# A change to a kernel

A Trainium2 kernel in Tile. Each change is traced through the code before it is run; then its result is given, and at the end why.

## The inputs

From the reference program:

~~~python
D_MODEL = 1024
BATCH = 1
SEQ = 1024
DEPTH = 1
N_MIXERS = 4
MIX_WIDTH = 256
HEAD_DIM = 64
N_HEADS = 4
NORM_EPS = 1e-6
NEG_INF = -1e30
GDN_CONV = 4
GDN_CHUNK = 64
SG_CHUNK = 128
SG_GROUPS = 4
SG_GROUP_DIM = MIX_WIDTH // SG_GROUPS
RWKV_DECAY_RANK = 64
RWKV_A_RANK = 64
RWKV_GN_EPS = 64e-5
RW_WIDTH = 3 * MIX_WIDTH + RWKV_DECAY_RANK + RWKV_A_RANK
NSA_KV_DIM = HEAD_DIM
NSA_CMP_LEN = 32
NSA_CMP_STRIDE = 16
NSA_CMP_RATIO = NSA_CMP_LEN // NSA_CMP_STRIDE
NSA_CMP_HIDDEN = 64
NSA_SEL_BLOCK = 64
NSA_N_SEL = 8
NSA_FORCE_BONUS = 1e4
NSA_WINDOW = 256
NSA_Q_BLOCK = 128
NSA_SEL_Q_BLOCK = 64
IN_SPLITS = (
    3 * MIX_WIDTH,
    N_HEADS,
    N_HEADS,
    MIX_WIDTH,
    MIX_WIDTH,
    MIX_WIDTH,
    MIX_WIDTH,
    RW_WIDTH,
    MIX_WIDTH,
    MIX_WIDTH,
    6 * NSA_KV_DIM,
    3 * N_HEADS,
    MIX_WIDTH,
    N_MIXERS * D_MODEL,
)
IN_OFFSETS = tuple(sum(IN_SPLITS[: i + 1]) for i in range(len(IN_SPLITS) - 1))
D_IN = sum(IN_SPLITS)
~~~

The reference program's inputs, by name, type and shape:

~~~text
x: float32 [1, 1024, 1024]
norm_gain: float32 [1, 1024]
w_in: float32 [1, 1024, 7956]
gdn_conv: float32 [1, 4, 768]
gdn_a_log: float32 [1, 4]
gdn_dt_bias: float32 [1, 4]
gdn_norm: float32 [1, 64]
sg_ln_gain: float32 [1, 256]
sg_ln_bias: float32 [1, 256]
sg_w_s: float32 [1, 4, 128, 128]
sg_b_s: float32 [1, 4, 128]
rw_mu: float32 [1, 896]
rw_w_up: float32 [1, 64, 256]
rw_w0: float32 [1, 256]
rw_a_up: float32 [1, 64, 256]
rw_a0: float32 [1, 256]
rw_k_k: float32 [1, 256]
rw_k_a: float32 [1, 256]
rw_r_k: float32 [1, 4, 64]
rw_gn_gain: float32 [1, 256]
rw_gn_bias: float32 [1, 256]
nsa_cmp_pos: float32 [1, 2, 32, 64]
nsa_cmp_w1: float32 [1, 2, 2048, 64]
nsa_cmp_w2: float32 [1, 2, 64, 64]
w_branch: float32 [1, 4, 256, 1024]
w_out: float32 [1, 1024, 1024]
final_gain: float32 [1024]
~~~

## The kernel

This version passes the check below. Parts that the changes do not touch are left out, as marked.

~~~python
import math
from contextlib import ExitStack
import numpy as np
import concourse.bacc as bacc
import concourse.bass as bass
import concourse.tile as tile
from concourse import mybir
from concourse.bass_utils import run_bass_kernel_spmd
F32 = mybir.dt.float32
F32R = mybir.dt.float32r
AF = mybir.ActivationFunctionType
OP = mybir.AluOpType
AX = mybir.AxisListType
PSUM = bass.MemoryType.PSUM
DRAM = bass.MemoryType.DRAM
T = 1024
D = 1024
KT = 8
KAPPA = math.exp(-0.5)
class Ctx:
    pass
def col_minus_row(G, t):
    G.nc.gpsimd.iota(t, pattern=[[1, 128]], base=0, channel_multiplier=-1, allow_small_or_imprecise_dtypes=True)
def setup(tc, ctx):
    G = Ctx()
    G.tc, G.nc, G.ctx = tc, tc.nc, ctx
    nc = tc.nc
    G.const = ctx.enter_context(tc.tile_pool(name="const", bufs=1))
    G.ps = ctx.enter_context(tc.tile_pool(name="ps", bufs=1, space=PSUM))
    G.dram = ctx.enter_context(tc.tile_pool(name="dr", bufs=1, space=DRAM))
    c = G.const
    G.ident = c.tile([128, 128], F32, name="ident")
    col_minus_row(G, G.ident)
    nc.vector.tensor_scalar(G.ident, G.ident, 0.0, None, op0=OP.is_equal)
    G.mk = c.tile([128, 4, 32], F32, name="mk")
    rel32 = G.mk[:, 0]
    for h in range(4):
        nc.gpsimd.iota(rel32[32 * h:32 * h + 32], pattern=[[1, 32]], base=0, channel_multiplier=-1,
                       allow_small_or_imprecise_dtypes=True)
    for b in range(3, -1, -1):
        nc.vector.tensor_scalar(G.mk[:, b], rel32, 0.0, None, op0=OP.is_gt if b < 2 else OP.is_ge)
    G.maskS, G.maskI = G.mk[:, 0], G.mk[:, 2]
    inv0 = c.tile([128, 8, 32], F32, name="inv0")
    for g in range(4):
        nc.gpsimd.iota(inv0[32 * g:32 * g + 32], pattern=[[-4, 8], [1, 32]], base=-g, channel_multiplier=0,
                       allow_small_or_imprecise_dtypes=True)
    nc.vector.tensor_scalar(inv0, inv0, 0.0, None, op0=OP.is_equal)
    G.inv0 = inv0
    G.mhalf = c.tile([128, 16], F32, name="mhalf")
    nc.vector.memset(G.mhalf, -0.5)
    G.phalf = c.tile([128, 8], F32, name="phalf")
    nc.scalar.activation(G.phalf, G.mhalf[:, 0:8], AF.Copy, scale=-1.0)
    G.blk = c.tile([128, 128], F32, name="blk")
    nc.vector.memset(G.blk, 0.0)
    for s in range(2):
        nc.vector.memset(G.blk[64 * s:64 * s + 64, 64 * s:64 * s + 64], 1.0)
    return G
def bank(G, name="m", bufs=2):
    return G.ps.tile([128, 512], F32, name=name, bufs=bufs)
def sbank(G):
    return bank(G, "sc", 3)
def pl(ap):
    return ap.rearrange("p (h i) -> p h i", h=2)
def unit_lower_inverse(G, pool, src, xt):
    nc = G.nc
    L = pool.tile([128, 32, 32], F32, name="invL")
    for c in range(4):
        nc.sync.dma_start(L[32 * c:32 * c + 32], src)
    X = pool.tile([128, 8, 32], F32, name="invX")
    nc.scalar.copy(X, G.inv0)
    pr = pool.tile([128, 16, 32], F32, name="invP")
# ... lines 72 to 76 left out
    for c in range(30, -1, -2):
        m, r0 = 32 - c, c // 4
        halves = [slice(r0, (r0 + 8) // 2), slice((r0 + 8) // 2, 8)] if r0 < 7 else [slice(7, 8)]
        for rs in halves:
            d = [128, rs.stop - rs.start, 2, m]
# ... lines 82 to 88 left out
    for r in range(4):
        for h in range(4):
# ... lines 91 to 93 left out
            if h % 2:
                nc.scalar.copy(d, a)
            else:
                nc.vector.tensor_copy(d, a)
def to_channels(G, yo):
    pt = sbank(G)
    ptv = pt.rearrange("q (m t) -> q m t", m=4)
    for m in range(4):
        G.nc.tensor.transpose(ptv[:, m], yo[:, 2 * m:2 * m + 2, :].rearrange("q n e -> q (n e)"), G.ident)
    return pt, pt.rearrange("q (m p h i) -> q h p m i", m=4, p=2, h=2)
def rwkv(G, src, zs, y, up, cols):
    tc, nc = G.tc, G.nc
    with tc.tile_pool(name="rw", bufs=1, reuse_waits="tile") as P:
        prm = P.tile([128, 21], F32, name="rwp")
        nc.sync.dma_start(prm, cols)
        upt = P.tile([128, 256], F32, name="upt")
        nc.sync.dma_start(upt, up)
        mu, kk_, rk_ = prm[:, 0:7], prm[:, 11:13], prm[:, 15:17]
        omu = P.tile([128, 7], F32, name="omu")
        nc.vector.tensor_scalar(omu, mu, -1.0, 1.0, op0=OP.mult, op1=OP.add)
        hw = P.tile([128, 4], F32, name="hw")
        nc.vector.tensor_scalar(hw, prm[:, 7:11], 0.5, None, op0=OP.mult)
        ka = P.tile([128, 2, 2], F32, name="ka")
        nc.vector.tensor_scalar(ka[:, 0], prm[:, 13:15], 0.5, None, op0=OP.mult)
        nc.vector.tensor_scalar(ka[:, 1], prm[:, 13:15], -0.5, 1.0, op0=OP.mult, op1=OP.add)
        smask = P.tile([128, 256], F32, name="smask")
        nc.vector.memset(smask, 1.0)
        nc.vector.memset(smask[:, 0::32], 0.0)
        mk2 = P.tile([128, 8, 32], F32, name="mk2")
# ... lines 123 to 125 left out
        AR = [P.tile([128, 8, 2, 2, 64], F32, name=f"AR{i}") for i in range(2)]
        BK = [P.tile([128, 8, 4, 64], F32, name=f"BK{i}") for i in range(2)]
        XT = [P.tile([128, 8, 128], F32, name=f"XT{i}") for i in range(2)]
        for t in AR[:1] + BK[:1] + XT[:1] + AR[1:] + BK[1:] + XT[1:]:
            nc.gpsimd.memset(t, 0.0)
        S = P.tile([128, 2, 64], F32, name="S", bufs=3)
        nc.vector.memset(S, 0.0)
        vtok = G.dram.tile([T, 256], F32, name="rw_vtok")
        lsc = G.dram.tile([128, 32, 32], F32, name="rw_lsc")
        for q in range(4):
            t0 = 256 * q
            raw = P.tile([128, 7, 257], F32, name="raw")
            if q == 0:
                nc.vector.memset(raw[:, :, 0:1], 0.0)
            src_t = src.rearrange("s p t -> p s t")
            if q == 0:
                nc.sync.dma_start(raw[:, :, 1:], src_t[:, :, 0:256])
            else:
                nc.sync.dma_start(raw, src_t[:, :, t0 - 1:t0 + 256])
            xs = P.tile([128, 7, 256], F32, name="xs")
            for s in (6, 2, 3, 0, 1, 4, 5):
                nc.scalar.activation(xs[:, s], raw[:, s, 1:257], AF.Copy, scale=omu[:, s:s + 1])
                nc.vector.scalar_tensor_tensor(xs[:, s], raw[:, s, 0:256], mu[:, s:s + 1], xs[:, s],
                                               op0=OP.mult, op1=OP.add)
            r, k, v = xs[:, 0:2], xs[:, 2:4], xs[:, 4:6]
            tw = P.tile([64, 256], F32, name="vt")
            nc.scalar.activation(tw, xs[0:64, 6], AF.Tanh)
            pw = bank(G)
            pa = bank(G)
            for p in range(2):
                nc.tensor.matmul(pw[:, 256 * p:256 * p + 256], upt[0:64, 128 * p:128 * p + 128], tw,
                                 start=True, stop=True)
                nc.tensor.matmul(pa[:, 256 * p:256 * p + 256], upt[64:128, 128 * p:128 * p + 128],
                                 xs[64:128, 6], start=True, stop=True)
            sg = P.tile([128, 2, 256], F32, name="sg")
            ta = P.tile([128, 2, 256], F32, name="ta")
            for p in range(2):
                nc.scalar.activation(sg[:, p], pw[:, 256 * p:256 * p + 256], AF.Tanh, scale=0.5,
                                     bias=hw[:, p:p + 1])
                nc.scalar.activation(ta[:, p], pa[:, 256 * p:256 * p + 256], AF.Tanh, scale=0.5,
                                     bias=hw[:, 2 + p:3 + p])
            nc.vector.tensor_scalar(sg, sg, 1.0, 0.5, op0=OP.add, op1=OP.mult)
            E2 = P.tile([128, 2, 256], F32, name="E2")
            for p in range(2):
                nc.vector.tensor_tensor_scan(E2[:, p], smask, sg[:, p], 0.0, op0=OP.mult, op1=OP.add)
            E0 = P.tile([128, 2, 256], F32, name="E0")
            E1 = P.tile([128, 2, 256], F32, name="E1")
            nc.vector.tensor_sub(E0, E2, sg)
            nc.scalar.activation(E0, E0, AF.Exp, scale=-KAPPA)
            nc.scalar.activation(E1, E2, AF.Exp, scale=-KAPPA)
            nc.scalar.activation(E2, E2, AF.Exp, scale=KAPPA)
            gdec = P.tile([128, 2, 8], F32, name="gdec", bufs=2)
            nc.vector.tensor_copy(gdec, E1[:, :, 31::32])
            kr = P.tile([128, 2, 256], F32, name="kr")
            k2 = P.tile([128, 2, 256], F32, name="k2")
            r2 = P.tile([128, 2, 256], F32, name="sg")
# ... lines 182 to 189 left out
            sq = P.tile([128, 2, 256], F32, name="sqab")
# ... lines 191 to 197 left out
            rc = P.tile([128, 8], F32, name="rc")
# ... lines 199 to 210 left out
            bv = P.tile([128, 2, 256], F32, name="bv", bufs=2)
# ... lines 212 to 218 left out
            for h in range(2):
                hs = slice(64 * h, 64 * h + 64)
                def bd(ap):
                    return ap[hs].rearrange("q n p c -> q p n c")[:, :, :, 32 * h:32 * h + 32]
                def cv(t):
                    return t[hs].rearrange("q p (n i) -> q p n i", i=32)
# ... lines 225 to 228 left out
            sv = P.tile([128, 8, 2, 64], F32, name="sv", bufs=2)
            for p in range(2):
                nc.gpsimd.memset(sv[64 * p:64 * p + 64, :, p], 0.0)
            for b in range(2):
# ... lines 233 to 235 left out
                vt = P.tile([128, 256], F32, name="vt")
# ... lines 237 to 242 left out
            BA = P.tile([128, 8, 2, 128], F32, name="BA", bufs=2)
# ... lines 244 to 258 left out
            O = P.tile([128, 8, 64], F32, name="O")
            def outputs(n, S, ar=ar, BA=BA, sv=sv, O=O):
                po = sbank(G)
                pov = po[:, :128]
                nc.tensor.matmul(pov, ar[:, n, 1].rearrange("q p c -> q (p c)"), S.rearrange("q p e -> q (p e)"), start=True, stop=False)
                last = nc.tensor.matmul(pov, BA[:, n, 1], sv[:, n].rearrange("q p e -> q (p e)"),
                                        start=False, stop=True)
                for p in range(2):
                    hs = slice(64 * p, 64 * p + 64)
                    nc.scalar.copy(O[hs, n], po[hs, hs])
                return last
            for n in range(8):
# ... lines 271 to 273 left out
                S2 = P.tile([128, 2, 64], F32, name="S", bufs=3)
                if n % 2 == 0:
# ... lines 276 to 280 left out
                    TBK = P.tile([128, 4, 128], F32, name="TBK", bufs=2)
# ... lines 282 to 290 left out
                R = P.tile([128, 64], F32, name="R", bufs=2)
# ... lines 292 to 300 left out
                Su = P.tile([128, 2, 64], F32, name="Sg", bufs=2)
# ... lines 302 to 305 left out
            st = P.tile([128, 3, 8], F32, name="st")
# ... lines 307 to 309 left out
            sqo = P.tile([128, 8, 64], F32, name="sqo")
            nc.scalar.activation(sqo, O, AF.Square)
            nc.vector.tensor_reduce(st[:, 1], sqo, axis=AX.X, op=OP.add)
            nc.vector.tensor_scalar(st[:, 1], st[:, 1], 1.0 / 64, 64e-5, op0=OP.mult, op1=OP.add)
            nc.gpsimd.tensor_tensor(st[:, 1], st[:, 1], G.mhalf[:, 0:8], op=OP.pow)
            nc.vector.tensor_mul(sqo, O, st[:, 1, :, None].to_broadcast([128, 8, 64]))
            def finish(t0=t0, o=sqo, bv=bv):
                pt, src_ = to_channels(G, o)
                zt = P.tile([128, 2, 256], F32, name="zt")
                nc.sync.dma_start(zt, zs.rearrange("p q t -> q p t")[:, :, t0:t0 + 256])
                for n2 in range(2):
                    for h in range(2):
                        for p in range(2):
                            hs = slice(64 * h, 64 * h + 64)
                            d = bv[hs, p].rearrange("q (m n i) -> q n m i", m=4, n=2)[:, n2]
                            nc.vector.scalar_tensor_tensor(d, src_[64 * n2:64 * n2 + 64, h, p], prm[hs, 17 + p:18 + p], d,
# ... lines 326 to 329 left out
def gdn(G, src, small, zs, y, conv, hp, gnw):
    tc, nc = G.tc, G.nc
    with tc.tile_pool(name="gd", bufs=1, reuse_waits="tile") as P:
        cw = P.tile([128, 6, 4], F32, name="cw")
        nc.sync.dma_start(cw, conv)
        hpt = P.tile([128, 2], F32, name="hpt")
        nc.sync.dma_start(hpt, hp)
        gw = P.tile([128, 1], F32, name="gw")
        nc.sync.dma_start(gw, gnw)
        nc.vector.tensor_scalar(gw, gw, 0.25, None, op0=OP.mult)
        KQ = [P.tile([128, 8, 2, 2, 64], F32, name=f"KQ{i}") for i in range(2)]
        XT = [P.tile([128, 8, 128], F32, name=f"gXT{i}") for i in range(2)]
        SA = [P.tile([128, 128], F32, name=f"gSA{i}") for i in range(2)]
        trib = P.tile([128, 4, 32], F32, name="trib")
        onb = P.tile([128, 4, 32], F32, name="onb")
        hb = P.tile([128, 2, 2, 64], F32, name="hb")
        for t in [trib, onb, hb] + KQ + XT + SA:
            nc.gpsimd.memset(t, 0.0)
        for h in range(4):
            hs = slice(32 * h, 32 * h + 32)
            nc.vector.tensor_copy(trib[hs, h], G.maskI[hs])
            nc.vector.memset(onb[hs, h], 1.0)
            nc.vector.memset(hb[hs, h // 2, h % 2], 1.0)
        ab = P.tile([128, 2, 32], F32, name="abp")
# ... lines 354 to 357 left out
        w_ = [P.tile([128, 32], F32, name=f"w{i}") for i in range(6)]
        xa, ax, e, z, z2, acc = w_
        nc.vector.tensor_scalar(xa, ab[:, 0], hpt[:, 1:2], None, op0=OP.add)
        nc.vector.scalar_tensor_tensor(ax, xa, -1.0, xa, op0=OP.mult, op1=OP.max)
        nc.scalar.activation(e, ax, AF.Exp, scale=-1.0)
        nc.vector.tensor_scalar(z, e, 2.0, None, op0=OP.add)
        nc.vector.reciprocal(z, z)
# ... lines 365 to 372 left out
        ea = P.tile([128, 1], F32, name="ea")
        nc.scalar.activation(ea, hpt[:, 0:1], AF.Exp)
        nc.vector.tensor_scalar(acc, acc, ea, -1.0, op0=OP.mult, op1=OP.mult)
        beta = P.tile([128, 32], F32, name="beta")
        nc.scalar.activation(beta, ab[:, 1], AF.Tanh, scale=0.5)
        nc.vector.tensor_scalar(beta, beta, 1.0, 0.5, op0=OP.add, op1=OP.mult)
        pg = bank(G)
# ... lines 380 to 384 left out
        gc = P.tile([128, 32], F32, name="gc")
        nc.vector.tensor_copy(gc, pg[:, 0:32])
        ko = P.tile([128, 32], F32, name="ko")
        nc.vector.tensor_sub(ko, pg[:, 32:64], gc)
        nc.scalar.activation(ko, ko, AF.Exp)
        egc = P.tile([128, 2, 32], F32, name="egc")
        nc.scalar.activation(egc[:, 0], gc, AF.Exp)
        nc.vector.tensor_scalar(egc[:, 1], egc[:, 0], -1.0, None, op0=OP.mult)
        gl = P.tile([128, 2, 32], F32, name="gl")
        nc.scalar.activation(gl, pg[:, 64:128].rearrange("q (p n) -> q p n", p=2), AF.Exp)
        DI = P.tile([128, 32, 32], F32, name="DI")
        DS = P.tile([128, 32, 32], F32, name="DS")
        eye = P.tile([128, 32], F32, name="eye")
# ... lines 398 to 405 left out
        ng = P.tile([128, 32], F32, name="ng")
        nc.vector.tensor_scalar(ng, G.maskI, 1.0, 1e30, op0=OP.subtract, op1=OP.mult)
# ... lines 408 to 411 left out
        S = P.tile([128, 2, 64], F32, name="gS", bufs=3)
        nc.vector.memset(S, 0.0)
        vtok = G.dram.tile([T, 256], F32, name="gd_vtok")
        lsc = G.dram.tile([128, 32, 32], F32, name="gd_lsc")
        slots = []
        for q in range(4):
            t0 = 256 * q
            c0 = 8 * q
            raw = P.tile([128, 6, 259], F32, name="graw")
            if q == 0:
                nc.vector.memset(raw[:, :, 0:3], 0.0)
            src_t = src.rearrange("s p t -> p s t")
            if q == 0:
                nc.sync.dma_start(raw[:, :, 3:], src_t[:, :, 0:256])
            else:
                nc.sync.dma_start(raw, src_t[:, :, t0 - 3:t0 + 256])
            cv_ = P.tile([128, 6, 256], F32, name="cvt")
# ... lines 429 to 433 left out
            th = P.tile([128, 6, 256], F32, name="gth")
# ... lines 435 to 441 left out
                    def cvw(t):
                        return t[hs, s0:s0 + 2].rearrange("q p (n i) -> q p n i", i=32)
# ... lines 444 to 447 left out
            rp = P.tile([128, 2, 8], F32, name="grp", bufs=2)
            TB = P.tile([128, 8, 128], F32, name="gTB", bufs=2)
            jk = P.tile([128, 128], F32, name="gjk")
# ... lines 451 to 463 left out
            cn = P.tile([128, 2, 8], F32, name="gcn", bufs=2)
# ... lines 465 to 467 left out
            hf = P.tile([128, 8], F32, name="ghf")
            slots.append(nc.gpsimd.tensor_tensor(hf, rp[:, 1], G.phalf, op=OP.pow))
            DL = P.tile([128, 8, 32], F32, name="DL")
            nc.vector.tensor_mul(DL, DS[:, c0:c0 + 8], cn[:, 1, :, None].to_broadcast([128, 8, 32]))
            for b in range(2):
# ... lines 473 to 476 left out
                vt = P.tile([128, 256], F32, name="gvt", bufs=2)
                nc.scalar.copy(vt, pv[:, :256])
                nc.sync.dma_start(vtok[t0 + 128 * b:t0 + 128 * b + 128], vt)
            V = P.tile([128, 8, 64], F32, name="gV", bufs=2)
# ... lines 481 to 484 left out
            KK = P.tile([128, 8, 3, 64], F32, name="gKK", bufs=2)
# ... lines 486 to 504 left out
            O = P.tile([128, 8, 64], F32, name="gO", bufs=2)
            def outputs(n, S, sa, kq=kq, KK=KK, O=O, c0=c0):
                pq = sbank(G)
                nc.tensor.matmul(pq[:, 0:128], kq[:, n, 1].rearrange("q p c -> q (p c)"),
                                 S.rearrange("q p e -> q (p e)"), start=True, stop=True)
                last = nc.tensor.matmul(pq[:, 128:256], KK[:, n, 1:3].rearrange("q w c -> q (w c)"), sa,
                                        start=True, stop=True)
                O1 = P.tile([128, 128], F32, name="gO1", bufs=2)
                nc.scalar.activation(O1, pq[:, 0:128], AF.Copy, scale=egc[:, 0, c0 + n:c0 + n + 1])
                for p in range(2):
                    hs = slice(64 * p, 64 * p + 64)
                    nc.vector.tensor_add(O[hs, n], pq[hs, 128 + 64 * p:192 + 64 * p], O1[hs, hs])
                return last
            for n in range(8):
# ... lines 519 to 522 left out
                S2 = P.tile([128, 2, 64], F32, name="gS", bufs=3)
# ... lines 524 to 529 left out
                Sg = P.tile([128, 2, 64], F32, name="gSg", bufs=2)
                for p in range(2):
                    nc.scalar.activation(Sg[:, p], S[:, p], AF.Copy, scale=gl[:, p, nn:nn + 1])
                R = P.tile([128, 2, 64], F32, name="gR", bufs=2)
# ... lines 534 to 545 left out
            sqo = P.tile([128, 8, 64], F32, name="gsqo")
            nc.scalar.activation(sqo, O, AF.Square)
            st = P.tile([128, 3, 8], F32, name="gst")
# ... lines 549 to 553 left out
            def finish(t0=t0, O=O):
                pt, src_ = to_channels(G, O)
                yc = P.tile([128, 2, 256], F32, name="ycg")
                zt = P.tile([128, 2, 256], F32, name="ztg")
                nc.sync.dma_start(zt, zs.rearrange("p q t -> q p t")[:, :, t0:t0 + 256])
                for n2 in range(2):
                    for h in range(2):
                        dst = yc[64 * h:64 * h + 64].rearrange("q p (m n i) -> q n p m i", m=4, n=2)[:, n2]
                        nc.scalar.copy(dst, src_[64 * n2:64 * n2 + 64, h])
                nc.vector.scalar_tensor_tensor(yc, yc, gw, zt, op0=OP.mult, op1=OP.mult)
                nc.sync.dma_start(y.rearrange("p q t -> q p t")[:, :, t0:t0 + 256], yc)
        finish()
    return slots
def gelu2(nc, x, t, engine_mul):
    nc.scalar.activation(t, x, AF.Square)
    nc.vector.tensor_scalar(t, t, 0.044715, 1.0, op0=OP.mult, op1=OP.add)
    engine_mul(t, t, x)
    nc.scalar.activation(t, t, AF.Tanh, scale=math.sqrt(2.0 / math.pi))
    nc.vector.scalar_tensor_tensor(x, t, 1.0, x, op0=OP.add, op1=OP.mult)
def gmlp(G, src, zs, y, ws, bs, lg, lb):
    tc, nc = G.tc, G.nc
    with tc.tile_pool(name="gm", bufs=1, reuse_waits="tile") as P:
        w = P.tile([128, 4, 128], F32, name="gmw")
        nc.sync.dma_start(w, ws)
        b = P.tile([128, 2, 128], F32, name="gmb")
        nc.sync.dma_start(b, bs)
        lt = P.tile([128, 2], F32, name="gmg")
        nc.sync.dma_start(lt, lg)
        l = P.tile([128, 4, 64], F32, name="gml")
        nc.sync.dma_start(l, lb)
        tril = P.tile([128, 128], F32, name="tril")
# ... lines 585 to 592 left out
        def front(half):
            t0 = 512 * half
            x = P.tile([128, 4, 512], F32, name="gmx", bufs=2)
            for a in (2, 3, 0, 1):
                nc.sync.dma_start(x[:, a], src[a][:, t0:t0 + 512])
            t = P.tile([128, 4, 512], F32, name="gmt")
            z = P.tile([128, 2, 512], F32, name="gmz", bufs=2)
# ... lines 600 to 602 left out
            vt = P.tile([128, 4, 4, 64], F32, name="gmv", bufs=2)
            st = P.tile([128, 2, 16], F32, name="gms", bufs=2)
            for n2 in range(2):
# ... lines 606 to 616 left out
                sq = P.tile([128, 8, 64], F32, name="gmq")
                nc.scalar.activation(sq, o, AF.Square)
                dve = nc.vector.tensor_reduce(st[:, 1, 8 * n2:8 * n2 + 8], sq, axis=AX.X, op=OP.add)
            nc.vector.tensor_scalar(st[:, 1], st[:, 1], 1.0 / 64, 4e-5, op0=OP.mult, op1=OP.add)
            nc.gpsimd.tensor_tensor(st[:, 1], st[:, 1], G.mhalf, op=OP.pow)
            gelu2(nc, x[:, 0:2], t[:, 0:2], nc.gpsimd.tensor_mul)
            dve = nc.vector.scalar_tensor_tensor(z, x[:, 0:2], 0.125, z, op0=OP.mult, op1=OP.mult)
            return pe, dve, z, vt, st
        def back(half, z, vt, st):
# ... lines 626 to 630 left out
            yt = P.tile([128, 2, 512], F32, name="gmy")
# ... lines 632 to 649 left out
NEG = -float(2 ** 100)
def nsa(G, early, slots, q, kv, small, zs, y, pos, w1, w2):
    tc, nc = G.tc, G.nc
    from_h = [2.0 ** (-8.0 * (h + 1) / 4) for h in range(4)]
    with tc.tile_pool(name="ns", bufs=1, reuse_waits="tile") as P0:
        P = P0
        KA = {}
        KB = {}
        VS = {}
        for s in (1, 2):
            KA[s] = P.tile([128, T], F32R, name=f"KA{s}")
            KB[s] = P.tile([128, T], F32R, name=f"KB{s}")
            VS[s] = P.tile([128, 8, 128], F32R, name=f"VS{s}")
        KA[0] = P.tile([128, 64], F32R, name="KA0")
        KB[0] = P.tile([128, 64], F32R, name="KB0")
        VC = P.tile([128, 2, 128], F32R, name="VC")
        QA = [P.tile([128, 4, 128], F32R, name=f"QA{i}") for i in range(2)]
        QB = [P.tile([128, 4, 128], F32R, name=f"QB{i}") for i in range(2)]
        i0, i1 = G.ident[64:96, 64:65], G.ident[64:96, 65:66]
        sl = early.tile([128, 4, 2], F32, name="nsl")
# ... lines 670 to 672 left out
        post = early.tile([128, T], F32, name="npos")
# ... lines 674 to 676 left out
        cm = early.tile([128, 8, 64], F32, name="ncm")
# ... lines 678 to 680 left out
        cv0 = early.tile([128, 64], F32, name="ncv")
# ... lines 682 to 684 left out
        fm = early.tile([128, 8, 16], F32, name="nfm")
        fn_ = early.tile([128, 8, 16], F32, name="nfn")
# ... lines 687 to 694 left out
        dg = early.tile([128, 128], F32, name="ndg")
        with tc.issue_after(slots[2].ins):
            col_minus_row(G, dg)
        fw = early.tile([128, 128], F32, name="nfw")
        nc.vector.tensor_scalar(fw, dg, 0.0, NEG, op0=OP.is_le, op1=OP.mult)
        nc.vector.tensor_scalar(dg, dg, 0.0, NEG, op0=OP.is_gt, op1=OP.mult)
        with tc.tile_pool(name="nt", bufs=1, reuse_waits="tile") as TP:
            kvt = TP.tile([128, 3, T], F32, name="kvt")
            for a in range(3):
                nc.sync.dma_start(kvt[:, a], kv[a])
            w1t = TP.tile([128, 32, 64], F32, name="w1t")
            nc.sync.dma_start(w1t, w1)
            w2t = TP.tile([128, 64], F32, name="w2t")
            nc.sync.dma_start(w2t, w2)
            pt_ = TP.tile([128, 32], F32, name="pt_")
            nc.sync.dma_start(pt_, pos)
            xp = TP.tile([128, 32, 64], F32, name="xp")
            nc.gpsimd.memset(xp[:, :, 63:64], 0.0)
            xv = kvt[:, 0].rearrange("q (n m) -> q m n", m=16)
            for a in range(2):
                for c in (0, 8):
                    ms = slice(16 * a + c, 16 * a + c + 8)
                    nc.vector.tensor_add(xp[:, ms, 0:63], xv[:, c:c + 8, a:a + 63],
                                         pt_[:, ms, None].to_broadcast([128, 8, 63]))
            ph = bank(G)
            for m in range(32):
                for s in range(2):
                    rs = slice(64 * s, 64 * s + 64)
                    nc.tensor.matmul(ph[rs, 0:64], w1t[rs, m], xp[rs, m], start=(m == 0), stop=(m == 31))
            hid = TP.tile([128, 64], F32, name="hid")
            ht = TP.tile([128, 64], F32, name="ht")
# ... lines 726 to 732 left out
            kc = TP.tile([64, 64], F32, name="kc")
            nc.vector.tensor_copy(kc, pk[0:64, 0:64])
            vc = TP.tile([64, 64], F32, name="vc")
            nc.vector.tensor_copy(vc, pv[0:64, 0:64])
            vz = TP.tile([128, 128], F32, name="vz")
# ... lines 738 to 742 left out
            nc.scalar.copy(VC[64:128, 1], VC[0:64, 0].bitcast(F32))
            for s, src in ((0, kc), (1, kvt[0:64, 1]), (2, kvt[0:64, 2])):
                a, b = KA[s], KB[s]
                nc.scalar.copy(a[0:64], src)
                nc.scalar.copy(b[64:128], a[0:64].bitcast(F32))
                nc.vector.tensor_sub(b[0:64], src, a[0:64].bitcast(F32))
            n64 = early.tile([128, 64], F32, name="n64")
            nc.gpsimd.iota(n64[64:96], pattern=[[16, 64]], base=31, channel_multiplier=0,
# ... lines 751 to 754 left out
            bs = early.tile([128, 2], F32, name="bs")
            nc.gpsimd.iota(bs[96:128], pattern=[[64, 2]], base=0, channel_multiplier=64,
                           allow_small_or_imprecise_dtypes=True)
            e2 = TP.tile([128, T], F32, name="e2")
# ... lines 759 to 769 left out
            gr = TP.tile([12, T], F32, name="gr")
# ... lines 771 to 774 left out
            gt = P.tile([128, 8, 4, 3], F32, name="ngt")
            nc.scalar.activation(gt.rearrange("q a b c -> q (a b c)"), pg[:, 0:96], AF.Tanh, scale=0.5)
            nc.vector.tensor_scalar(gt, gt, 1.0, 0.5, op0=OP.add, op1=OP.mult)
        with tc.tile_pool(name="nm", bufs=1, reuse_waits="tile") as P:
            def scores(po, h, K, s, c0, n, qa, qb):
                nc.tensor.matmul(po, qa[0:K, h], KA[s][0:K, c0:c0 + n], start=True, stop=False)
                nc.tensor.matmul(po, qb[:, h], KB[s][:, c0:c0 + n], start=False, stop=True)
            def stage_a(i):
                qs = slice(128 * i, 128 * i + 128)
                qa, qb = QA[i % 2], QB[i % 2]
                q4 = P.tile([64, 4, 128], F32, name="q4", bufs=2)
                for p in range(2):
                    nc.sync.dma_start(q4[:, 2 * p:2 * p + 2], q[p][:, qs].rearrange("(h d) t -> d h t", h=2))
                nc.scalar.activation(qa[0:64], q4, AF.Copy, scale=0.125)
                nc.vector.scalar_tensor_tensor(qb[64:128], q4, 0.125, qa[0:64].bitcast(F32),
                                               op0=OP.mult, op1=OP.subtract)
                nc.scalar.copy(qb[0:64], qa[0:64].bitcast(F32))
                for h in range(4):
                    nc.vector.tensor_scalar(qa[64:96, h], post[64:96, qs], sl[64:96, h, 1:2], sl[64:96, h, 0:1],
                                            op0=OP.mult, op1=OP.add)
                pc = bank(G)
                pcv = pc[:, 0:256].rearrange("q (h n) -> q h n", h=4)
                for h in range(4):
                    scores(pcv[:, h], h, 96, 0, 0, 64, qa, qb)
                ec = P.tile([128, 4, 64], F32, name="ec", bufs=2)
                nc.vector.tensor_add(ec, pcv, cm[:, i, None, :].to_broadcast([128, 4, 64]))
                mx = P.tile([128, 4, 4], F32, name="mx", bufs=2)
# ... lines 802 to 811 left out
                s1 = P.tile([128, 64], F32, name="s1", bufs=2)
                nc.vector.tensor_reduce(s1, ec.rearrange("q h n -> q n h"), axis=AX.X, op=OP.add)
                im = P.tile([128, 2, 16], F32, name="im", bufs=2)
# ... lines 815 to 820 left out
                m8 = P.tile([128, 8], F32, name="m8", bufs=2)
# ... lines 822 to 832 left out
                ch = P.tile([128, 2, 256], F32R, name="ch", bufs=2)
# ... lines 834 to 836 left out
            def stage_b(i, qs, qa, qb, ch):
                pieces = []
                for s, k0 in ((2, max(0, i - 2)), (1, 0)):
                    nk = 128 * (i + 1 - k0)
                    groups = [(c, min(512, nk - c)) for c in range(0, nk, 512)]
                    Pt = [P.tile([128, 4, 512], F32, name="P", bufs=3) for _ in groups]
                    ss = P.tile([128, 3, 4], F32, name="ss", bufs=2)
                    m2 = P.tile([128, 4, 2], F32, name="m2", bufs=2)
                    for h in range(4):
                        pp = []
                        for gi, (c, n) in enumerate(groups):
                            pz = sbank(G)
                            scores(pz[:, :n], h, 112 if s == 1 else 96, s, 128 * k0 + c, n, qa, qb)
                            if c + n == nk:
                                nc.vector.tensor_add(pz[:, n - 128:n], pz[:, n - 128:n], dg)
                            if s == 2 and i >= 2:
                                nc.vector.tensor_add(pz[:, 0:128], pz[:, 0:128], fw)
                            nc.vector.tensor_reduce(m2[:, h, gi:gi + 1], pz[:, :n], axis=AX.X, op=OP.max, negate=True)
                            pp.append(pz)
                        if len(groups) > 1:
                            nc.vector.tensor_tensor(m2[:, h, 0:1], m2[:, h, 0:1], m2[:, h, 1:2], op=OP.min)
# ... lines 858 to 864 left out
                    for gi, (c, n) in enumerate(groups):
# ... lines 866 to 868 left out
                        for kk in range(n // 128):
                            pieces.append((s, k0 + c // 128 + kk, Pt[gi], kk))
                return pieces
            def stage_c(i, qs, ch, pieces):
                po = bank(G, "acc", 1)
                pend = []
                def products(idx, s, kt, hi, lo):
                    nc.tensor.matmul(po, VS[s][:, kt], hi, start=(idx == 0), stop=False)
                    nc.tensor.matmul(po, VS[s][:, kt], lo, start=False, stop=(idx == len(pieces) - 1))
                    if idx == 0:
                        pov = po.rearrange("q (p h t) -> q h p t", p=2, h=2)
                        for w in range(2):
                            for h in range(2):
                                nc.tensor.matmul(pov[:, h], VC[:, h], ch[:, w].rearrange("q (p t) -> q p t", p=2),
                                                 start=False, stop=False)
                for idx, (s, kt, Pt, kk) in enumerate(pieces):
                    pt = bank(G) if idx % 2 else sbank(G)
                    for h in range(4):
                        tr = nc.tensor.transpose(pt[:, 128 * h:128 * h + 128], Pt[:, h, 128 * kk:128 * kk + 128],
                                                 G.ident)
                    hi = P.tile([128, 512], F32R, name="phi", bufs=3)
                    lo = P.tile([128, 512], F32R, name="plo", bufs=3)
                    nc.scalar.copy(hi, pt)
                    nc.vector.tensor_sub(lo, pt, hi.bitcast(F32))
                    pend.append((idx, s, kt, hi, lo))
                    if idx >= 1:
                        with tc.issue_after(tr.ins):
                            products(*pend.pop(0))
                while pend:
                    products(*pend.pop(0))
                ot = P.tile([64, 512], F32, name="ot", bufs=2)
                nc.scalar.copy(ot, po[64:128])
                yt = P.tile([128, 2, 128], F32, name="yt", bufs=2)
# ... lines 902 to 905 left out
                zt = P.tile([128, 2, 128], F32, name="ztn", bufs=2)
# ... lines 907 to 911 left out
            A = stage_a(0)
            for i in range(8):
                pieces = stage_b(i, *A)
                cur = A
                if i < 7:
                    A = stage_a(i + 1)
                stage_c(i, cur[0], cur[3], pieces)
def body(tc, xT, x, w, wsm, rw_up, rw_cols, gd_conv, gd_hp, gd_gw, gm_ws, gm_bs, gm_lg, gm_lb,
         ns_pos, ns_w1, ns_w2, wb, wo, gains, fgain, out):
    nc = tc.nc
    with ExitStack() as ctx:
        G = setup(tc, ctx)
        hpool = ctx.enter_context(tc.tile_pool(name="h", bufs=1))
        sp = ctx.enter_context(tc.tile_pool(name="stream", bufs=1))
        gn = G.const.tile([128, 8], F32, name="gains")
        nc.sync.dma_start(gn, gains)
        one = G.const.tile([128, 1], F32, name="one")
        nc.vector.memset(one, 1.0)
        hh = hpool.tile([128, 8, T], F32R, name="hh")
        hl = hpool.tile([128, 8, T], F32R, name="hl")
        def load_w(src, k0, n):
            wt = sp.tile([128, 4, 128], F32, name="wt", bufs=3)
            nc.sync.dma_start(wt[:, :, :n], src[:, k0:k0 + 4])
            return wt
        def split_w(wt, eng=nc.gpsimd, pool=sp, bufs=3):
            wh = pool.tile([128, 4, 128], F32R, name="wh", bufs=bufs)
            nc.scalar.copy(wh, wt)
            wl = pool.tile([128, 4, 128], F32R, name="wl", bufs=bufs)
            eng.tensor_sub(wl, wt, wh.bitcast(F32))
            return wh, wl
        def col_tile(c, evac):
            parts = []
            for kh in range(2):
                wt = load_w(w[c], 4 * kh, 128)
                with tc.high_priority():
                    parts.append(split_w(wt, nc.vector))
            for th in range(2):
                sl = slice(512 * th, 512 * th + 512)
                p = bank(G, "st", 2)
                for k in range(8):
# ... lines 952 to 957 left out
        def stage():
            return sp.tile([128, 512], F32, name="stg", bufs=4)
        def park(dst):
            def f(p, sl):
                s = stage()
                nc.scalar.copy(s, p)
                nc.scalar.dma_start(dst[:, sl], s)
            return f
        def park_silu(dst):
            def f(p, sl):
                t = stage()
                nc.scalar.activation(t, p, AF.Tanh, scale=0.5)
                s = stage()
                nc.scalar.copy(s, p)
                nc.vector.scalar_tensor_tensor(s, t, 1.0, s, op0=OP.add, op1=OP.mult)
                nc.scalar.dma_start(dst[:, sl], s)
            return f
        def park_gate(dst):
            def f(p, sl):
                t = stage()
                nc.scalar.activation(t, p, AF.Tanh, scale=0.5)
                nc.scalar.dma_start(dst[:, sl], t)
            return f
        def dtiles(name, n):
            return [G.dram.tile([128, T], F32, name=f"{name}{i}") for i in range(n)]
        Y = [G.dram.tile([2, 128, T], F32, name=f"y{i}_") for i in range(4)]
        Z = [G.dram.tile([2, 128, T], F32, name=f"z{i}_") for i in range(4)]
        rwd = G.dram.tile([7, 128, T], F32, name="rwd")
        gdd = G.dram.tile([6, 128, T], F32, name="gdd")
        gmd = dtiles("gmd", 4)
        nqd = dtiles("nqd", 2)
        nkd = dtiles("nkd", 3)
        gate = dtiles("gate", 32)
        smd = G.dram.tile([20, T], F32, name="smd")
        first = (6, 2, 3)
        with tc.tile_pool(name="xp", bufs=1) as XP:
            banks = [[bank(G, tag, n) for _ in range(2)] for tag, n in (("st", 2), ("m", 2), ("sc", 3))]
            def load_x(pc, a):
                if a == 0:
                    xs[pc] = XP.tile([128, 8, 256], F32, name="xt", bufs=3)
                ks = slice(4 * a, 4 * a + 4)
                nc.sync.dma_start(xs[pc][:, ks], xT.rearrange("k p t -> p k t")[:, ks, 256 * pc:256 * pc + 256])
            def stats(pc):
                xt = xs[pc]
                s2 = XP.tile([128, 8, 256], F32, name="xsq", bufs=2)
                for a in range(2):
                    ks = slice(4 * a, 4 * a + 4)
                    nc.scalar.activation(s2[:, ks], xt[:, ks], AF.Square)
                    nc.vector.tensor_add(s2[:, 4 * a:4 * a + 2], s2[:, 4 * a:4 * a + 2], s2[:, 4 * a + 2:4 * a + 4])
                nc.vector.tensor_add(s2[:, 0:2], s2[:, 0:2], s2[:, 4:6])
                pss = bank(G, "sc", 3) if pc == 2 else bank(G, "acc", 1)
                for t in range(2):
                    for k in range(2):
                        nc.tensor.matmul(pss[:, t:t + 1], s2[:, k, 128 * t:128 * t + 128], one, start=(k == 0), stop=(k == 1))
                rs = XP.tile([128, 2], F32, name="xrs", bufs=2)
                nc.vector.tensor_scalar(rs, pss[:, 0:2], 1.0 / D, 1e-6, op0=OP.mult, op1=OP.add)
                nc.gpsimd.tensor_tensor(rs, rs, G.mhalf[:, 0:2], op=OP.pow)
                return rs, pss[:, 256:512]
            def spread(rs, pb):
                with tc.issue_after(after.ins):
                    for t in range(2):
                        nc.tensor.transpose(pb[:, 128 * t:128 * t + 128], rs[:, t:t + 1].to_broadcast([128, 128]), G.ident)
                return pb
            def apply(pc, rb):
                xt, sl = xs[pc], slice(256 * pc, 256 * pc + 256)
                for k in range(8):
                    nc.vector.scalar_tensor_tensor(xt[:, k], xt[:, k], gn[:, k:k + 1], rb, op0=OP.mult, op1=OP.mult)
                    nc.scalar.copy(hh[:, k, sl], xt[:, k])
                    (nc.gpsimd if k % 3 == 1 else nc.vector).tensor_sub(hl[:, k, sl], xt[:, k], hh[:, k, sl].bitcast(F32))
            def products(pc, ks, j, parts):
                sl = slice(256 * pc, 256 * pc + 256)
                p = banks[j][pc // 2][:, 256 * (pc % 2):256 * (pc % 2) + 256]
                for k in ks:
                    wh, wl = w0[j][k // 4]
                    for n in parts:
                        a, b = ((wh, hh), (wh, hl), (wl, hh))[n]
                        ins = nc.tensor.matmul(p, a[:, k % 4], b[:, k, sl], start=(k + n == 0), stop=(k == 7 and n == 2))
                return ins
            def load_w0(j, kh):
                w0[j].append(split_w(load_w(w[C_RW + first[j]], 4 * kh, 128), pool=XP, bufs=6))
            xs, w0 = {}, [[], [], []]
            for a in range(2):
                load_x(0, a)
                for k in range(4 * a, 4 * a + 4):
                    if k % 2 == 0 and k > 4 * a:
                        load_w0(0, a)
                    nc.scalar.activation(hh[:, k, 0:256], xs[0][:, k], AF.Copy, scale=gn[:, k:k + 1])
                    nc.vector.scalar_tensor_tensor(hl[:, k, 0:256], xs[0][:, k], gn[:, k:k + 1],
                                                   hh[:, k, 0:256].bitcast(F32), op0=OP.mult, op1=OP.subtract)
                load_w0(1, a)
            for a in range(2):
                load_x(1, a)
            for kh in range(2):
                load_w0(2, kh)
            t1 = stats(1)
            for kh in range(2):
                for parts in ((0, 1), (2,)):
                    for j in range(2):
                        after = products(0, range(4 * kh, 4 * kh + 4), j, parts)
            after = products(0, range(K1), 2, (0, 1, 2))
            apply(1, spread(*t1))
            t0 = stats(0)
            after = products(0, range(K1, 8), 2, (0, 1, 2))
            for pc in range(1, 4):
                if pc < 3:
                    for a in range(2):
                        load_x(pc + 1, a)
                    ts = stats(pc + 1)
                for k in range(8):
                    for j in range(3):
                        after = products(pc, [k], j, (0, 1, 2))
                    if pc == 1 and k == K3:
                        rb0 = XP.tile([128, 256], F32, name="xrb")
                        nc.scalar.copy(rb0, spread(*t0))
                    if k == K2:
                        if pc < 3:
                            apply(pc + 1, spread(*ts))
                        else:
                            apply(0, rb0)
                if pc == 1:
                    for j, i in enumerate(first):
                        t = stage()
                        nc.vector.tensor_mul(t[:, 0:256], banks[j][0][:, 0:256], rb0)
                        nc.scalar.copy(t[:, 256:512], banks[j][0][:, 256:512])
                        nc.sync.dma_start(rwd[i][:, 0:512], t)
                if pc == 3:
                    for j, i in enumerate(first):
                        park(rwd[i])(banks[j][1], slice(512, 1024))
        for i in (0, 1, 4, 5):
            col_tile(C_RW + i, park(rwd[i]))
        for i in range(2):
            col_tile(C_RWZ + i, park_silu(Z[2][i]))
        with tc.tile_pool(name="sm", bufs=1, reuse_waits="tile") as SM:
            ws = SM.tile([128, 8, 2, 32], F32R, name="ws")
            wz = SM.tile([128, 8, 2, 32], F32, name="wz")
# ... lines 1093 to 1096 left out
            for th in range(2):
                sl = slice(512 * th, 512 * th + 512)
                p = bank(G, "st", 2)
                for k in range(8):
# ... lines 1101 to 1112 left out
        with tc.tile_pool(name="npre", bufs=1, reuse_waits="tile") as NP:
# ... lines 1114 to 1126 left out
        with tc.tile_pool(name="wo0", bufs=1, reuse_waits="tile") as W0:
            def out_weights(pool, half):
                a = pool.tile([128, 8, 512], F32R, name=f"woh{half}")
                b = pool.tile([128, 8, 512], F32R, name=f"wol{half}")
                for k in range(8):
                    t = pool.tile([128, 512], F32, name="wot", bufs=2)
                    nc.sync.dma_start(t, wo[k][:, 512 * half:512 * half + 512])
                    nc.scalar.copy(a[:, k], t)
                    nc.gpsimd.tensor_sub(b[:, k], t, a[:, k].bitcast(F32))
                return a, b
            with tc.tile_pool(name="mg", bufs=1, reuse_waits="tile") as M:
                yh = [[M.tile([128, T], F32R, name=f"yh{i}{k}") for k in range(2)] for i in range(4)]
                yl = [[M.tile([128, T], F32R, name=f"yl{i}{k}") for k in range(2)] for i in range(4)]
                for i in (2, 0, 3, 1):
                    for k in range(2):
                        for th in range(2):
                            sl = slice(512 * th, 512 * th + 512)
                            yr = M.tile([128, 512], F32, name="yr", bufs=2)
                            nc.sync.dma_start(yr, Y[i][k][:, sl])
# ... lines 1146 to 1151 left out
                mh = hpool.tile([128, 8, T], F32R, name="hh")
                ml = hpool.tile([128, 8, T], F32R, name="hl")
                for j in range(8):
                    ws_ = [split_w(load_w(wb[j, a], 0, 128), nc.vector) for a in range(2)]
                    for th in range(2):
                        sl = slice(512 * th, 512 * th + 512)
                        for i in range(4):
                            g = stage() if i % 2 else M.tile([128, 512], F32, name="gt", bufs=3)
                            nc.sync.dma_start(g, gate[8 * i + j][:, sl])
                            wbh, wbl = ws_[i // 2]
                            pb = bank(G, *(("sc", 3), ("st", 2))[i % 2])
                            for k in range(2):
                                kk = 2 * (i % 2) + k
# ... lines 1165 to 1167 left out
                            if i == 0:
                                mx = M.tile([128, 512], F32, name="mx", bufs=2)
                                nc.vector.scalar_tensor_tensor(mx, g, 1.0, pb, op0=OP.add, op1=OP.mult)
                            else:
                                last = nc.vector.scalar_tensor_tensor(g, g, 1.0, pb, op0=OP.add, op1=OP.mult)
                                (nc.vector if j == 7 else nc.gpsimd).tensor_add(mx, mx, g)
                            if i == 2 and j + th:
                                with tc.issue_after(last.ins):
                                    split_mixed()
                        def split_mixed(j=j, sl=sl, mx=mx):
                            nc.scalar.copy(mh[:, j, sl], mx)
                            nc.vector.tensor_sub(ml[:, j, sl], mx, mh[:, j, sl].bitcast(F32))
                split_mixed()
            with tc.tile_pool(name="fin", bufs=1, reuse_waits="tile") as FP:
                fg = FP.tile([128, T], F32, name="fg")
                nc.sync.dma_start(fg, fgain)
                wo_half1 = out_weights(FP, 1)
                o0 = FP.tile([128, 8, 512], F32, name="o0")
                ss = FP.tile([128, 8, 2], F32, name="ss")
                for half, (a, b) in enumerate((wo_half0, wo_half1)):
                    sl = slice(512 * half, 512 * half + 512)
                    for t in range(8):
                        ts = slice(128 * t, 128 * t + 128)
                        xr = FP.tile([128, 512], F32, name="xr", bufs=2)
                        nc.sync.dma_start(xr, x[t][:, sl])
# ... lines 1193 to 1198 left out
                        o2 = FP.tile([128, D], F32, name="o1", bufs=2) if half else None
                        o = o2[:, 512:] if half else o0[:, t]
                        nc.vector.tensor_add(o, p, xr)
                        jk = FP.tile([128, 512], F32, name="jk", bufs=2)
                        nc.scalar.activation(jk, o, AF.Square, scale=D ** -0.5, accum_out=ss[:, t, half:half + 1])
                        if half:
                            r = FP.tile([128, 1], F32, name="r", bufs=2)
                            nc.vector.tensor_scalar(r, ss[:, t, 1:2], ss[:, t, 0:1], 1e-6, op0=OP.add, op1=OP.add)
                            nc.gpsimd.tensor_tensor(r, r, G.mhalf[:, 0:1], op=OP.pow)
                            nc.scalar.activation(o2[:, 0:512], o0[:, t], AF.Copy, scale=r)
                            nc.vector.scalar_tensor_tensor(o, o, r, fg[:, sl], op0=OP.mult, op1=OP.mult)
                            nc.sync.dma_start(out[t], o2)
                        else:
                            nc.gpsimd.tensor_mul(o, o, fg[:, sl])
W = 256
_OFF = np.cumsum([0, 3 * W, 4, 4, W, W, W, W, 896, W, W, 384, 12, W, 4 * D])
(O_QKV, O_A, O_B, O_GZ, O_U, O_V, O_SZ, O_RW, O_RZ, O_Q, O_KV, O_G, O_NZ, O_M, _END) = [int(v) for v in _OFF]
_COLS = []
def _take(off, n):
    first = len(_COLS)
    _COLS.extend(range(off + 128 * i, off + 128 * i + 128) for i in range(n))
    return first
C_RW, C_RWZ, C_GD, C_GDZ = _take(O_RW, 7), _take(O_RZ, 2), _take(O_QKV, 6), _take(O_GZ, 2)
C_NK, C_NQ, C_NZ = _take(O_KV, 3), _take(O_Q, 2), _take(O_NZ, 2)
C_GM, C_GMZ, C_MG = _take(O_U, 4), _take(O_SZ, 2), _take(O_M, 32)
_PERM = np.concatenate([np.arange(r.start, r.stop) for r in _COLS])
_SMALL = np.concatenate([np.arange(O_A, O_A + 8), np.arange(O_G, O_G + 12)])
def _layout(x, norm_gain, w_in, gdn_conv, gdn_a_log, gdn_dt_bias, gdn_norm, sg_ln_gain, sg_ln_bias,
            sg_w_s, sg_b_s, rw_mu, rw_w_up, rw_w0, rw_a_up, rw_a0, rw_k_k, rw_k_a, rw_r_k, rw_gn_gain,
            rw_gn_bias, nsa_cmp_pos, nsa_cmp_w1, nsa_cmp_w2, w_branch, w_out, final_gain):
    def col(a):
        return a.reshape(-1, 128).T
    wi = w_in[0]
    xx = x[0]
    return dict(
        xT=xx.T.reshape(8, 128, T),
        x=xx.reshape(8, 128, D),
        w=wi[:, _PERM].reshape(8, 128, len(_COLS), 128).transpose(2, 1, 0, 3),
# ... lines 1237 to 1242 left out
        gd_gw=np.tile(gdn_norm[0], 2)[:, None],
# ... lines 1244 to 1246 left out
        gm_lb=np.tile(sg_ln_bias[0].reshape(4, 64)[None], (128, 1, 1)),
# ... lines 1248 to 1251 left out
        wo=w_out[0].reshape(8, 128, D),
        gains=col(norm_gain[0]),
        fgain=np.tile(final_gain, (128, 1)),
    )
def kernel(**inputs):
# ... lines 1257 to 1260 left out
    for n, a in arrays.items():
        name = f"in_{n}_dram"
        ins[name] = np.ascontiguousarray(a)
        args.append(nc.dram_tensor(name, a.shape, mybir.dt.from_np(a.dtype), kind="ExternalInput").ap())
    o = nc.dram_tensor("out_0_dram", (8, 128, D), F32, kind="ExternalOutput").ap()
# ... lines 1266 to 1270 left out
~~~

## The check

Each version is built for the chip and then run in the instruction-level simulator with its race detector on. The run must end, and the outputs must be finite and agree with the reference within bounds. A version can fail by a data race, a semaphore race, a deadlock, NaN or inf, wrong values, a read of memory that it has not written, or a refusal by the build. The simulator fills memory that was never written with NaN and refuses most reads of bytes that still belong to an earlier tile. Tile gives a tile its slot at its first write; tiles of one tag take their slots in the order in which the code first writes them, while other ready work may be reordered; a deadlock over slots is found when the kernel is built.

## Change 1, to the kernel above

~~~diff
--- before.py
+++ after.py
@@ -21,7 +21,7 @@
     pass
 def col_minus_row(G, t):
     G.nc.gpsimd.iota(t, pattern=[[1, 128]], base=0, channel_multiplier=-1, allow_small_or_imprecise_dtypes=True)
-def setup(tc, ctx):
+def setup(tc, ctx, gains):
     G = Ctx()
     G.tc, G.nc, G.ctx = tc, tc.nc, ctx
     nc = tc.nc
@@ -29,6 +29,10 @@
     G.ps = ctx.enter_context(tc.tile_pool(name="ps", bufs=1, space=PSUM))
     G.dram = ctx.enter_context(tc.tile_pool(name="dr", bufs=1, space=DRAM))
     c = G.const
+    G.gn = c.tile([128, 8], F32, name="gains")
+    nc.scalar.dma_start(G.gn, gains)
+    G.zero = c.tile([128, 512], F32R, name="zero")
+    nc.vector.memset(G.zero.bitcast(F32), 0.0)
     G.ident = c.tile([128, 128], F32, name="ident")
     col_minus_row(G, G.ident)
     nc.vector.tensor_scalar(G.ident, G.ident, 0.0, None, op0=OP.is_equal)
@@ -49,7 +53,6 @@
     G.mhalf = c.tile([128, 16], F32, name="mhalf")
     nc.vector.memset(G.mhalf, -0.5)
     G.phalf = c.tile([128, 8], F32, name="phalf")
-    nc.scalar.activation(G.phalf, G.mhalf[:, 0:8], AF.Copy, scale=-1.0)
     G.blk = c.tile([128, 128], F32, name="blk")
     nc.vector.memset(G.blk, 0.0)
     for s in range(2):
@@ -920,19 +923,20 @@
          ns_pos, ns_w1, ns_w2, wb, wo, gains, fgain, out):
     nc = tc.nc
     with ExitStack() as ctx:
-        G = setup(tc, ctx)
+        G = setup(tc, ctx, gains)
         hpool = ctx.enter_context(tc.tile_pool(name="h", bufs=1))
         sp = ctx.enter_context(tc.tile_pool(name="stream", bufs=1))
-        gn = G.const.tile([128, 8], F32, name="gains")
-        nc.sync.dma_start(gn, gains)
+        gn = G.gn
         one = G.const.tile([128, 1], F32, name="one")
         nc.vector.memset(one, 1.0)
         hh = hpool.tile([128, 8, T], F32R, name="hh")
         hl = hpool.tile([128, 8, T], F32R, name="hl")
-        def load_w(src, k0, n):
+        def load_w(src, k0, n, queue=nc.sync):
             wt = sp.tile([128, 4, 128], F32, name="wt", bufs=3)
-            nc.sync.dma_start(wt[:, :, :n], src[:, k0:k0 + 4])
+            queue.dma_start(wt[:, :, :n], src[:, k0:k0 + 4])
             return wt
+        first_w = [load_w(w[C_RW + 6], 0, 128, nc.scalar)]
+        nc.scalar.activation(G.phalf, G.mhalf[:, 0:8], AF.Copy, scale=-1.0)
         def split_w(wt, eng=nc.gpsimd, pool=sp, bufs=3):
             wh = pool.tile([128, 4, 128], F32R, name="wh", bufs=bufs)
             nc.scalar.copy(wh, wt)
@@ -992,11 +996,14 @@
         first = (6, 2, 3)
         with tc.tile_pool(name="xp", bufs=1) as XP:
             banks = [[bank(G, tag, n) for _ in range(2)] for tag, n in (("st", 2), ("m", 2), ("sc", 3))]
+            spare = bank(G, "sc", 3)
+            for _ in range(9):
+                nc.tensor.matmul(spare, G.zero[:, 0:128], G.zero, start=True, stop=True)
             def load_x(pc, a):
                 if a == 0:
                     xs[pc] = XP.tile([128, 8, 256], F32, name="xt", bufs=3)
-                ks = slice(4 * a, 4 * a + 4)
-                nc.sync.dma_start(xs[pc][:, ks], xT.rearrange("k p t -> p k t")[:, ks, 256 * pc:256 * pc + 256])
+                for ks in (slice(0, 2), slice(2, 4)) if pc + a == 0 else (slice(4 * a, 4 * a + 4),):
+                    nc.sync.dma_start(xs[pc][:, ks], xT.rearrange("k p t -> p k t")[:, ks, 256 * pc:256 * pc + 256])
             def stats(pc):
                 xt = xs[pc]
                 s2 = XP.tile([128, 8, 256], F32, name="xsq", bufs=2)
@@ -1034,7 +1041,8 @@
                         ins = nc.tensor.matmul(p, a[:, k % 4], b[:, k, sl], start=(k + n == 0), stop=(k == 7 and n == 2))
                 return ins
             def load_w0(j, kh):
-                w0[j].append(split_w(load_w(w[C_RW + first[j]], 4 * kh, 128), pool=XP, bufs=6))
+                wt = first_w.pop() if first_w else load_w(w[C_RW + first[j]], 4 * kh, 128)
+                w0[j].append(split_w(wt, pool=XP, bufs=6))
             xs, w0 = {}, [[], [], []]
             for a in range(2):
                 load_x(0, a)
~~~

### Trace

1. The diff, hunk by hunk.
   - `setup` gains the parameter `gains`.
   - `G.gn` (tag `gains`, [128, 8]) moves to the front of `const`; its DMA goes from `nc.sync` to `nc.scalar`.
   - `G.zero`, [128, 512] F32R, is new in `const`: 2048 bytes per partition, zeroed by VectorE through a bitcast.
   - The `phalf` activation leaves `setup` and comes after `first_w`.
   - `load_w` gets a `queue` argument; `first_w` takes an early `wt` tile.
   - `spare` is a new tile of PSUM tag `sc` (3 slots), with nine matmuls into it.
   - `load_x(0, 0)` becomes two DMAs of two k-planes each.
   - `load_w0` pops `first_w` once.

2. `gains`: `body` receives it and calls `setup(tc, ctx, gains)`. The tile is still [128, 8] and `gn = G.gn` precedes every read (`scale=gn[:, k:k + 1]`, `apply`). The ACT queue may issue a plain DMA. Tile tracks the write on `G.gn`, so the first activation waits for its completion.

3. `phalf`: is it written before a read? Its printed reader is `nc.gpsimd.tensor_tensor(hf, rp[:, 1], G.phalf, op=OP.pow)` in `gdn`, far later. Its source `G.mhalf` is filled by `nc.vector.memset(G.mhalf, -0.5)` in `setup`. The value is still 0.5.

4. `first_w`: does it hold the right weights? It loads `w[C_RW + 6]`, planes 0 to 3. The first `load_w0` call is at a=0, k=2: `load_w0(0, 0)`, with `first[0]` = 6 and `4 * kh` = 0. The same block is meant. `pop` empties the list; the second call, `load_w0(1, 0)`, loads `first[1]` = 2 normally. The last, `load_w0(2, 1)`, loads w[C_RW + 3] from plane 4. Six `wt` tiles pass through three slots, each read by `split_w`, and `first_w` is first in both writes and reads. No cycle arises.

5. `load_x`: for pc + a = 0 the slices are 0:2 and 2:4, which together fill planes 0 to 3. For (0, 1) the slice is 4:8; for (1, 0) it is 0:4; for (3, 1) it is 4:8. All planes are covered, and source and destination use the same `ks`.

6. `spare` and PSUM: does a fourth `sc` tile lock? Slots go out at first writes, in code order: `spare`; `banks[2][0]` in `products(0, range(K1), 2, ...)`; `pss` of `stats(2)`; `banks[2][1]` at pc=2. The first three fill the three slots. The fourth takes the slot of `spare`, whose only accessors are the nine matmuls, already complete without waiting on anything later. No cycle. The banks in total are st 2 + m 2 + sc 3 + acc 1 = 8, unchanged.

7. The nine matmuls: the stationary operand is [128, 128], the moving one [128, 512], the output 512 fp32 or one bank, all legal sizes. Each has `start=True`, which clears bits only in its own bank. `banks[2][1]` later starts with `start=(k + n == 0)`, true at its first product, so it overwrites. Although its slot held `spare`, no stale sum enters. The zeros are finite and unread. Its operands wait for the memset over the same bytes.

8. Is a zero memset through `bitcast(F32)` accepted as the source of an F32R matmul? Zero is the same value in either form. The Trainium skill does not say whether a build check looks at the writer's dtype. This stays open and carries no weight.

9. Space: `G.zero` sits in `const` for the whole kernel, so the fullest phase must bear 2048 more bytes. The merge phase has `const`, `h`, `stream`, `wo0` and `mg` open together. In bytes per partition:
   - `const` before: ident 512, mk 512, inv0 1024, mhalf 64, phalf 32, blk 512, gains 32, one 4 padded to 32 = 2720.
   - `h`: `hh` and `hl`, 8 × 1024 × 4 each = 65536; `mh` and `ml` reuse the tags.
   - `stream`: wt, wh and wl at 3 × 2048 each = 18432; stg 4 × 2048 = 8192; together 26624.
   - `wo0`: woh0 and wol0 at 16384 each, wot 2 × 2048; together 36864.
   - `mg`: yh and yl, 16 tiles × 4096 = 65536; yr 4096, gt 6144, mx 4096; together 79872.

10. The call that makes `wo_half0` is in left-out lines. It must lie between the printed definition of `out_weights` and the use in `enumerate((wo_half0, wo_half1))`. The definition is followed directly by `with tc.tile_pool(name="mg"...)`, and `split_mixed()` directly by `fin`, so the call falls inside `mg`. Its three tags count in that phase whichever open pool they use.

11. Sum before: 2720 + 65536 + 26624 + 36864 + 79872 = 211616. The Trainium skill's SBUF page gives trn2 224 KiB active less 16 KiB of DMA-descriptor scratch, about 208 KiB: 229376 − 16384 = 212992. The old version's merge phase stays about 1,200 bytes below that.

12. Sum after: 211616 + 2048 = 213664, which exceeds 212992 by 672 bytes. Does anything shrink? `gains` only moved, `wt` keeps 3 slots, and no tile is removed. Left-out lines can only add tags to these pools. The `xp` pool is closed by then, but `const` is not, since `ctx` holds it to the end.

13. The `fin` phase, for comparison, adds fg 4096, weights 32768, wot 4096, o0 16384, xr 4096, o1 8192, jk 4096 and a few small tiles: under 75 KiB against 79872 bytes in `mg`. The merge phase is tighter than the `fin` phase.

14. Weighing: the new loads, the slot order and the accumulation all close. The remaining fault is the permanent 2 KiB of `G.zero`, which takes the merge phase past the SBUF budget on every schedule and would be met while pools are laid out, before any simulation. The doubt left is the exact limit, which is given as approximate. The forecast is a build refusal for lack of space.

Verdict before the run: the build refuses it (chance of passing: 24 in 100).

### Result

The version passed the check. It also gave the right result on a Trainium2 chip.

## Why change 1 passed

A near version was refused by the build:

~~~text
AssertionError: memset: ap has dtype dt.float32r, which MEMSET cannot write (the compiler back end fails NEFF generation with NCC_IXCG864, an ISA check); memset a float32 bitcast of the access pattern instead, ap.bitcast(dt.float32), which fills it with the constant's float32 bits (a float32r matmul truncates the low 12 mantissa bits of whatever the tile holds)
  line 1275, in kernel: body(tc, *args, o)
  line 926, in body: G = setup(tc, ctx, gains)
  line 35, in setup: nc.vector.memset(G.zero, 0.0)
~~~

From that version to this one:

~~~diff
--- before.py
+++ after.py
@@ -33,5 +33,5 @@
     nc.scalar.dma_start(G.gn, gains)
     G.zero = c.tile([128, 512], F32R, name="zero")
-    nc.vector.memset(G.zero, 0.0)
+    nc.vector.memset(G.zero.bitcast(F32), 0.0)
     G.ident = c.tile([128, 128], F32, name="ident")
     col_minus_row(G, G.ident)
~~~

The easiest place to break was the new zero tile. `G.zero` is declared `F32R` because it is both operands of `nc.tensor.matmul(spare, G.zero[:, 0:128], G.zero, ...)`, yet VectorE must fill it. The near version wrote `nc.vector.memset(G.zero, 0.0)` and was refused: the message says MEMSET cannot write float32r and names NCC_IXCG864. Here `nc.vector.memset(G.zero.bitcast(F32), 0.0)` writes the same bytes as float32. The message's note that a float32r matmul truncates the low 12 mantissa bits does no harm, since zero has none. The deciding rule comes from the message.

The rest holds by the code. `spare` is the first `sc` tile written, and only the nine matmuls access it, so its slot can be reused. A later group in that bank opens with `start=(k + n == 0)`, which by the Trainium skill's PSUM page clears the bits and overwrites. `first_w` holds exactly the block that the first `load_w0(0, 0)` needs. The slices 0:2 and 2:4 cover planes 0 to 3. `G.phalf` is written long before `gdn` reads it.

The trace in hindsight. Step 12 went wrong, on the base of step 11: "exceeds 212992 by 672 bytes". Recounted, the printed tiles of the merge phase do give 211616 bytes before and 213664 after, but the build accepted them. The assumption was that the Trainium skill's "≈208 KiB", which takes off 16 KiB of DMA-descriptor scratch, is this kernel's limit; the kernel sets `dynamic_dma_scratch_size=4096` in a left-out line, and no printed line sets that limit. A 672-byte excess over a figure that takes off 16 KiB of scratch was no proof of refusal here, since a left-out line sets `dynamic_dma_scratch_size=4096`. Step 14's claim that `G.zero` takes the merge phase past the budget "on every schedule" was therefore false too. The result does not show which figure the builder uses.

Step 8 found the operand that really decides and then gave it "no weight". It asked only about the matmul's source, not whether MEMSET may write the tile's dtype. The printed code offered a hint: other views of F32R tiles that VectorE reads are also taken through `.bitcast(F32)`. The steps on slots, weights and slices stand.

To carry over. When a change adds a float32r tile filled by memset, check that the memset writes a float32 bitcast of it. Do not forecast a space refusal from the skill page's SBUF figure before knowing the kernel's `dynamic_dma_scratch_size`: the page takes off 16 KiB of DMA-descriptor scratch, and this kernel sets 4096.
